# A change to a kernel

A Trainium2 kernel in Tile. Each change is traced through the code before it is run; then its result is given, and at the end why.

## The inputs

From the reference program:

~~~python
D_MODEL = 1024
BATCH = 1
SEQ = 512
DEPTH = 1
DEC_BATCH = 1
DEC_SEQ = 64
PAST_LEN = 1024
CHUNK = 64
D_MIX = D_MODEL
N_HEADS = 8
HEAD_DIM = 64
ATTN_DIM = N_HEADS * HEAD_DIM
IDX_HEADS = 8
IDX_DIM = 64
TOPK_MAX = 256
CONV_DIM = D_MIX - ATTN_DIM
CONV_WIDTH = 31
D_FF = 4 * D_MODEL
Q_BLOCK = CHUNK
EPS = 1e-6
NEG_INF = -1e30
PROJ_SIZES = (ATTN_DIM, ATTN_DIM, ATTN_DIM, IDX_HEADS * IDX_DIM, IDX_DIM, IDX_HEADS, CONV_DIM, CONV_DIM)
PROJ_DIM = int(sum(PROJ_SIZES))
PROJ_SPLITS = tuple(int(v) for v in np.cumsum(PROJ_SIZES)[:-1])
kernel_name = "hybrid_dsa_conformer_stream_step"
_drawn_inputs = setup_inputs
def setup_inputs(seed: int = 0) -> dict:
    key = jax.random.key(seed)
    ks = jax.random.split(key, 24)
    nrm = lambda k, shape, scale: jax.random.normal(k, shape, jnp.float32) * scale
    return {
        "x_prompt": nrm(ks[0], (BATCH, SEQ, D_MODEL), 1.0),
        "x_sample": nrm(ks[1], (DEC_BATCH, DEC_SEQ, D_MODEL), 1.0),
        "c_prompt": nrm(ks[2], (BATCH, D_MODEL), 1.0),
        "c_sample": nrm(ks[3], (DEC_BATCH, D_MODEL), 1.0),
        "cache_k": nrm(ks[4], (DEPTH, DEC_BATCH, PAST_LEN, N_HEADS, HEAD_DIM), 1.0),
        "cache_v": nrm(ks[5], (DEPTH, DEC_BATCH, PAST_LEN, N_HEADS, HEAD_DIM), 1.0),
        "cache_kidx": nrm(ks[6], (DEPTH, DEC_BATCH, PAST_LEN, IDX_DIM), 1.0),
        "state_conv": nrm(ks[7], (DEPTH, DEC_BATCH, CONV_WIDTH - 1, CONV_DIM), 0.5),
        "w_ada": nrm(ks[8], (DEPTH, D_MODEL, 6 * D_MODEL), 0.5 * D_MODEL ** -0.5),
        "b_ada": nrm(ks[9], (DEPTH, 6 * D_MODEL), 0.02),
        "norm1_g": 1.0 + nrm(ks[10], (DEPTH, D_MODEL), 0.02),
        "w_in": nrm(ks[11], (DEPTH, D_MODEL, PROJ_DIM), D_MODEL ** -0.5),
        "conv_w": nrm(ks[12], (DEPTH, CONV_WIDTH, CONV_DIM), CONV_WIDTH ** -0.5),
        "conv_b": nrm(ks[13], (DEPTH, CONV_DIM), 0.02),
        "conv_ln_g": 1.0 + nrm(ks[14], (DEPTH, CONV_DIM), 0.02),
        "conv_ln_b": nrm(ks[15], (DEPTH, CONV_DIM), 0.02),
        "w_out": nrm(ks[16], (DEPTH, D_MIX, D_MODEL), D_MIX ** -0.5),
        "norm2_g": 1.0 + nrm(ks[17], (DEPTH, D_MODEL), 0.02),
        "w_ff1": nrm(ks[18], (DEPTH, D_MODEL, D_FF), D_MODEL ** -0.5),
        "w_ff2": nrm(ks[19], (DEPTH, D_FF, D_MODEL), D_FF ** -0.5),
        "final_g": 1.0 + nrm(ks[20], (D_MODEL,), 0.02),
    }
def setup_inputs(seed=0):
    import zlib
    import numpy as np
    out = dict(_drawn_inputs(seed))
    spreads = {}
    factors = {'cache_k': 3.119,
     'norm1_g': 2.803,
     'conv_b': 8.0,
     'conv_ln_g': 26.945,
     'conv_ln_b': 25.196,
     'norm2_g': 6.245,
     'final_g': 8.379}
    for name, (base, spread) in spreads.items():
        noise = np.random.default_rng([zlib.crc32(name.encode()), seed]).standard_normal(out[name].shape)
        drawn = base * np.exp(spread * noise) if base else spread * noise
        out[name] = __import__('jax').numpy.asarray(drawn.astype(out[name].dtype))
    for name, factor in factors.items():
        out[name] = (out[name] * factor).astype(out[name].dtype)
    return out
~~~

## The kernel

This version passes the check below. Parts that the changes do not touch are left out, as marked.

~~~python
from contextlib import ExitStack
import concourse.bass as bass
import concourse.tile as tile
from concourse import mybir
from concourse._compat import with_exitstack
FT = mybir.dt.float32
FR = mybir.dt.float32r
AF = mybir.ActivationFunctionType
OP = mybir.AluOpType
AX = mybir.AxisListType
D = 1024
NK = 8
SEQ, SAMP = 512, 64
TOK = SEQ + SAMP
HALF = TOK // 2
PAST = 1024
KEYS = PAST + SAMP
FF = 4096
W = 31
HALO = W - 1
UW = HALO + SEQ + HALO + SAMP
CW = UW - HALO
EPS = 1e-6
NEG = -1e30
SENT = -3e38
BIG = 1e33
SLOPES = [2.0 ** -(h + 1) for h in range(8)]
C_QI, C_KI, C_GA, C_GB = 1536, 2048, 2120, 2632
@with_exitstack
def step_kernel(ctx: ExitStack, tc: tile.TileContext, io):
# ... lines 31 to 37 stand in the diff
    ps = ctx.enter_context(tc.tile_pool(name="ps", bufs=1, space=bass.MemoryType.PSUM))
    def bt(shape, dt, name):
        return big.tile(shape, dt, name=name, tag="b")
    def mt(shape, dt, name):
        return med.tile(shape, dt, name=name, tag="m")
    def bank(tag, bufs, shape=(128, 512)):
        return ps.tile(list(shape), FT, name="ps_" + tag, tag=tag, bufs=bufs)
    def p_acc():
        return bank("acc", 3)
    def p_lg():
        return bank("lg", 2)
    def p_tp():
        return bank("tp", 2)
    def p_av():
        return bank("av", 1)
    def f(ap):
        return ap.bitcast(FT)
    def copy_to(eng, out, in_, scale=None):
        if eng is act:
            act.activation(out, in_, AF.Copy, scale=1.0 if scale is None else scale)
        elif scale is None:
            eng.tensor_copy(out, in_)
        else:
            eng.tensor_scalar(out, in_, scale, None, op0=OP.mult)
    def sub(eng, out, a, b):
        eng.tensor_tensor(out, a, b, op=OP.subtract)
    x_p, x_s = io["x_prompt"][0], io["x_sample"][0]
    w_ada, w_in, w_out = io["w_ada"][0], io["w_in"][0], io["w_out"][0]
    w_ff1, w_ff2 = io["w_ff1"][0], io["w_ff2"][0]
    rows = cst.tile([128, 128], FT, name="rows")
    R_C, R_B, R_G1, R_G2, R_CB, R_LG, R_LB, R_N = 0, 16, 64, 72, 80, 84, 88, 92
    for r, ap in ((R_C, io["c_prompt"]), (R_C + 8, io["c_sample"]), (R_B, io["b_ada"]), (R_G1, io["norm1_g"]),
                  (R_G2, io["norm2_g"]), (R_CB, io["conv_b"]), (R_LG, io["conv_ln_g"]), (R_LB, io["conv_ln_b"])):
        n = ap.shape[1] // 128
        nc.sync.dma_start(rows[r:r + n, :], ap.rearrange("o (n c) -> (o n) c", c=128))
    xt = []
    for i in range(5):
        n = 128 if i < 4 else SAMP
# ... lines 76 to 94 stand in the diff
        nc.sync.dma_start(raw[:, :, :nc_], src[r0:r0 + 1024, c0:c0 + nc_].rearrange("(k p) c -> p k c", p=128))
# ... lines 96 to 103 stand in the diff
    ident = cst.tile([128, 128], FT, name="ident")
    par = cst.tile([128, 128], FT, name="par")
    ones = cst.tile([128, 128], FT, name="ones")
    onec = cst.tile([128, 128], FT, name="onec")
    eps = cst.tile([128, 1], FT, name="eps")
    diag = cst.tile([128, 12, 128], FR, name="diag")
    jp = mt([128, 128], FT, "jp")
    pool.iota(jp, pattern=[[1, 128]], base=0, channel_multiplier=-1, allow_small_or_imprecise_dtypes=True)
    dve.tensor_scalar(ident, jp, 0.0, None, op0=OP.is_equal)
# ... lines 113 to 117 left out
    dve.tensor_tensor(par, par, ident, op=OP.add)
# ... lines 119 to 123 left out
    for p in range(4):
        for s in range(2):
            r = slice(64 * s, 64 * s + 64)
            pool.tensor_scalar(diag[r, 8 + p, :], ident[r], -SLOPES[2 * p + s], 1.0, op0=OP.mult, op1=OP.mult)
    cols = cst.tile([128, 128], FT, name="cols")
    t = p_tp()
    pe.transpose(t[:, :R_N], rows[:R_N, :], ident[:R_N, :R_N])
    copy_to(dve, cols[:, :R_N], t[:, :R_N])
    cs = cst.tile([128, NK, 32], FT, name="cs")
    pool.memset(cs, 0.0)
# ... lines 134 to 157 stand in the diff
            m = mod[:, which, s, :]
# ... lines 159 to 215 stand in the diff
        return pool
    def evac_stack(dst, scale):
        def go(j, t, cs_):
            A, B = slice(0, 64), slice(64, 128)
            p = t[:, :HALF]
            copy_to(act, dst[A, 0, cs_], p[A], scale)
            copy_to(act, dst[B, 1, cs_], p[B], scale)
            for o, s, hi in ((dst[B, 0, cs_], A, dst[A, 0, cs_]), (dst[A, 1, cs_], B, dst[B, 1, cs_])):
                if scale is None:
                    sub(dve, o, p[s], f(hi))
                else:
                    dve.scalar_tensor_tensor(o, p[s], scale, f(hi), op0=OP.mult, op1=OP.subtract)
        return go
    kiw = bt([128, 2, TOK], FT, "kiw")
    kip = bt([128, 2, TOK], FR, "kip")
    def evac_ki(j, t, cs_):
        A, B = slice(0, 64), slice(64, 128)
        p = t[:, :HALF]
        copy_to(dve, kiw[:72, 0, cs_], p[:72])
        copy_to(act, kip[A, 0, cs_], p[A])
        copy_to(act, kip[B, 0, cs_], p[A])
        sub(dve, kip[A, 1, cs_], p[A], f(kip[A, 0, cs_]))
# ... lines 238 to 252 stand in the diff
    for b in range(2):
        t = p_tp()
        for c in range(4):
            pe.transpose(t[:, 128 * c:128 * c + 128], ckr[:, 4 * b + c].rearrange("p a d -> p (a d)"), ident)
        r = slice(512 * b, 512 * b + 512)
        copy_to(act, kic[0][:, r], t)
        sub(dve, kic[1][:, r], t, f(kic[0][:, r]))
    kiwt = cst.tile([128, 5, 72], FT, name="kiwt")
    t = p_tp()
    for i in range(5):
        n = 128 if i < 4 else SAMP
# ... lines 264 to 271 stand in the diff
    wss = cst.tile([128, 4], FT, name="wss")
    wv = kiwt[:SAMP, 4, 64:72].rearrange("p (a s) -> p a s", s=2)
    for s in range(2):
        dve.tensor_scalar(wss[64 * s:64 * s + 64, :], wv[:, :, s], C8, None, op0=OP.mult)
    NKEY = [128, 256, 384, 512]
    score = [None] + [cst.tile([128, NKEY[i]], FT, name=f"score{i}") for i in (1, 2, 3)]
    dm = [cst.tile([128, NKEY[i]], FR, name=f"dm{i}") for i in range(4)]
# ... lines 279 to 294 left out
    for p in range(4):
# ... lines 296 to 302 left out
            act.activation(r[:, a:b], t[:, :b - a], AF.Relu)
        if p == 0:
            dve.tensor_scalar(sacc, r, wss[:, 0:1], None, op0=OP.mult)
        else:
            dve.scalar_tensor_tensor(sacc, r, wss[:, p:p + 1], sacc, op0=OP.mult, op1=OP.add)
    sful = bt([128, KEYS], FT, "sful")
    for c, (a, b) in enumerate(CH):
# ... lines 310 to 318 stand in the diff
        pool.iota(d, pattern=[[-1, n]], base=128 * i, channel_multiplier=1, allow_small_or_imprecise_dtypes=True)
        act.activation(d, d, AF.Abs)
# ... lines 321 to 369 stand in the diff
    cw = cst.tile([128, W, 4], FT, name="cw")
    t = p_tp()
    pe.transpose(t[:, :124], cw_rows[:124], ident[:124, :124])
    copy_to(act, cw.rearrange("p w c -> p (w c)"), t[:, :124])
    scr = mt([128, 512], FT, "scr")
    nc.sync.dma_start(scr[:HALO], io["state_conv"][0, 0])
    t = p_tp()
    for c in range(4):
        pe.transpose(t[:, 32 * c:32 * c + HALO], scr[:HALO, 128 * c:128 * c + 128], ident[:HALO, :HALO])
    hal = cst.tile([128, 4, 32], FT, name="hal")
    copy_to(act, hal[:, :, :HALO], t[:, :128].rearrange("p (c x) -> p c x", x=32)[:, :, :HALO])
    cso = bt([HALO, 2, 512], FT, "cso")
    def tok_ranges(j):
        if j == 0:
            return ((0, HALF, HALO),)
# ... lines 385 to 391 stand in the diff
            act.activation(sig[:, 0, cs_], t[:, :HALF], AF.Sigmoid)
        def evac_ga(j, t, cs_):
            for a, b, o in tok_ranges(j):
                dve.tensor_tensor(u[c][:, o:o + b - a], t[:, a:b], sig[:, 0, HALF * j + a:HALF * j + b], op=OP.mult)
# ... lines 396 to 423 stand in the diff
    ksn = cst.tile([128, 4, 2, SAMP], FR, name="ksn")
    skv = cst.tile([64, 2, 512], FT, name="skv")
    st = {}
    def qkv(p):
        qs = bt([128, 2, TOK], FR, "qstack")
        kn = bt([128, 2, TOK], FR, "knat")
        kv = bt([128, 2, TOK], FT, "kvf")
        def evac_k(j, t, cs_):
            copy_to(act, kn[:, 0, cs_], t[:, :HALF])
            sub(dve, kn[:, 1, cs_], t[:, :HALF], f(kn[:, 0, cs_]))
            copy_to(dve, kv[:, 0, cs_], t[:, :HALF])
        def evac_v(j, t, cs_):
            copy_to(act, kv[:, 1, cs_], t[:, :HALF])
# ... lines 437 to 443 stand in the diff
            d = bt([128, 2, SEQ], FR, "kdup")
            for r in range(2):
                nc.gpsimd.dma_start(d[64 * r:64 * r + 64], kn[64 * s:64 * s + 64, :, :SEQ])
            kd.append(d)
        pool.tensor_scalar(ksn[:, p], f(kn[:, :, S]), 1.0, 1.0, op0=OP.mult, op1=OP.mult)
        for dst, src in ((qbd[A, p, 0, 0:64], qs[A, 0, S]), (qbd[A, p, 1, 0:64], qs[B, 0, S]),
# ... lines 450 to 455 stand in the diff
            t = p_tp()
            for i in range(4):
                pe.transpose(t[:, 128 * i:128 * i + 128], kv[:, z, 128 * i:128 * i + 128], ident)
# ... lines 459 to 465 stand in the diff
        st[p] = (qs, kd, tok[1])
    def softmax(tiles, pt, rows_n=128):
        n_t = len(tiles)
        m = sml.tile([128, 8], FT, name="mx", tag="mx")
        for c, (t, n, o) in enumerate(tiles):
            dve.tensor_reduce(m[:, c:c + 1], t[:, :n], axis=AX.X, op=OP.max, negate=n_t == 1)
        if n_t > 1:
            dve.tensor_reduce(m[:, 3:4], m[:, :n_t], axis=AX.X, op=OP.max, negate=True)
        nm = m[:, 0:1] if n_t == 1 else m[:, 3:4]
# ... lines 475 to 481 left out
    def attn_prompt(p):
        qs, kd, vt = st[p]
        av = p_av()
        for i in range(4):
            n = NKEY[i]
            pts = []
            for s in range(2):
                t = p_lg()
                lhs = qs[:, s, 128 * i:128 * i + 128]
                pe.matmul(t[:, :n], lhsT=lhs, rhs=kd[s][:, 0, :n], start=True, stop=False)
                pe.matmul(t[:, :n], lhsT=lhs, rhs=kd[s][:, 1, :n], start=False, stop=False)
                pe.matmul(t[:, :n], lhsT=diag[:, 2 * p + s, :], rhs=dm[i], start=False, stop=True)
                pt = mt([128, 512], FT, "prob")
                softmax([(t, n, 0)], pt)
                t2 = p_tp()
                for c in range(i + 1):
                    pe.transpose(t2[:, 128 * c:128 * c + 128], pt[:, 128 * c:128 * c + 128], ident)
# ... lines 499 to 504 stand in the diff
                              rhs=pts[s][:, 128 * c:128 * c + 128], start=c == 0, stop=c == i, tile_position=(0, 64 * s),
# ... lines 506 to 511 stand in the diff
        cv = bt([128, 8, 128], FT, "cv")
        nc.sync.dma_start(cv, io["cache_v"][0, 0].rearrange("(i p) h d -> p i (h d)", p=128)[:, :, 128 * p:128 * p + 128])
        kT = [bt([128, 1024], FR, "kTs") for _ in range(2)]
        for b in range(2):
            t = p_tp()
            for c in range(4):
                pe.transpose(t[:, 128 * c:128 * c + 128], ck[:, 4 * b + c], ident)
# ... lines 519 to 524 stand in the diff
            n = b - a
            kk = [kT[z][:, a:b] for z in range(2)] if c < 2 else [ksn[:, p, z] for z in range(2)]
            for x, (ql, kl) in enumerate(((0, 0), (0, 1), (1, 0))):
                pe.matmul(t[:, :n], lhsT=qbd[:, p, ql], rhs=kk[kl], start=x == 0, stop=False)
            pe.matmul(t[:, :n], lhsT=diag[:, 8 + p, :], rhs=dms[:, a:b], start=False, stop=True)
# ... lines 530 to 535 stand in the diff
            w = 4 if b < 2 else 1
            n = 128 if b < 2 else 64
            for c in range(w):
                o = 512 * b + 128 * c
                pe.transpose(t[:n, 128 * c:128 * c + 128], pt[:, o:o + n], ident)
            copy_to(act if b else dve, pT[:n, 4 * b:4 * b + w].rearrange("p c q -> p (c q)"), t[:n, :128 * w])
        av = p_av()
        for c in range(9):
            for s in range(2):
                n = 128 if c < 8 else 64
                lhs = cv[:, c, 64 * s:64 * s + 64] if c < 8 else skv[:, 1, 128 * p + 64 * s:128 * p + 64 * s + 64]
                pe.matmul(av[64 * s:64 * s + 64, :64], lhsT=lhs, rhs=pT[:n, c, 64 * s:64 * s + 64],
# ... lines 548 to 582 stand in the diff
        pool.tensor_tensor(sm, sm, yc[2], op=OP.add)
        pool.tensor_tensor(sm, sm, yc[3], op=OP.add)
        YR = ((0, SEQ, 0), (SEQ, TOK, SEQ + HALO))
        mean = [p_av(), p_tp()]
        for (a, b, o), t in zip(YR, mean):
            pe.matmul(t[:, :b - a], lhsT=onec, rhs=sm[:, o:o + b - a], start=True, stop=True)
        xc = [bt([128, 2, TOK], FT, "xc") for _ in range(4)]
        for c in range(4):
            for (a, b, o), t in zip(YR, mean):
                sub(dve, xc[c][:, 0, a:b], yc[c][:, o:o + b - a], t[:, :b - a])
            act.activation(xc[c][:, 1], xc[c][:, 0], AF.Square)
        s2 = bt([128, 2, TOK], FT, "s2")
        pool.tensor_tensor(s2[:, 0], xc[0][:, 1], xc[1][:, 1], op=OP.add)
        pool.tensor_tensor(s2[:, 0], s2[:, 0], xc[2][:, 1], op=OP.add)
        pool.tensor_tensor(s2[:, 0], s2[:, 0], xc[3][:, 1], op=OP.add)
        bcast_rstd(s2[:, 0], 1.0 / 512.0, s2[:, 1])
        for c in range(4):
            m = bt([128, 2, TOK], FR, "mix")
            dve.tensor_tensor(xc[c][:, 0], xc[c][:, 0], s2[:, 1], op=OP.mult)
            act.activation(xc[c][:, 1], xc[c][:, 0], AF.Silu, bias=cols[:, R_LB + c:R_LB + c + 1],
                           scale=cols[:, R_LG + c:R_LG + c + 1])
# ... lines 604 to 615 stand in the diff
    for kk in range(4):
        t = bt([128, 2, TOK], FT, "x1")
# ... lines 618 to 636 stand in the diff
        n = bt([128, 2, TOK], FT, "xn")
        dve.tensor_tensor(n[:, 0], x1[k // 2][:, k % 2], s2[:, 1], op=OP.mult)
        h2.append(modulate(n[:, 0], k, SC2, SH2))
    NP_ = 4
    KP = FF // 128 // NP_
    for part in range(NP_):
        act2 = []
        for m in range(KP):
            a = bt([128, 2, TOK], FR, "a")
            r = bt([128, 2, TOK], FT, "r")
            def evac(j, t, cs_, a=a, r=r):
                act.activation(r[:, 0, cs_], t[:, :HALF], AF.Relu)
                dve.tensor_tensor(r[:, 1, cs_], r[:, 0, cs_], r[:, 0, cs_], op=OP.mult)
                copy_to(act, a[:, 0, cs_], r[:, 1, cs_])
                sub(dve, a[:, 1, cs_], r[:, 1, cs_], f(a[:, 0, cs_]))
# ... lines 652 to 654 left out
        for m in range(NK):
# ... lines 656 to 659 left out
            xm = x1[m // 2][:, m % 2]
            for j in range(2):
                t = p_acc()
                cs_ = slice(HALF * j, HALF * j + HALF)
                for k in range(KP):
                    hi, lo, _ = ws[k // 8]
# ... lines 666 to 675 left out
    for i in range(5):
        n = 128 if i < 4 else SAMP
        y = bt([128, D], FT, "y")
        for b in range(2):
# ... lines 680 to 684 left out
            junk = mt([128, 512], FT, "junk2")
# ... lines 686 to 698 left out
def kernel(**inputs):
# ... lines 700 to 703 left out
    arrays, io = {}, {}
    for name in _INS:
# ... lines 706 to 709 left out
        io[name] = nc.dram_tensor(name, a.shape, mybir.dt.from_np(a.dtype), kind="ExternalInput").ap()
    for name, shape in _OUTS:
        io[name] = nc.dram_tensor(name, shape, FT, kind="ExternalOutput").ap()
# ... lines 713 to 716 left out
~~~

## The check

Each version is built for the chip and then run in the instruction-level simulator with its race detector on. The run must end, and the outputs must be finite and agree with the reference within bounds. A version can fail by a data race, a semaphore race, a deadlock, NaN or inf, wrong values, a read of memory that it has not written, or a refusal by the build. The simulator fills memory that was never written with NaN and refuses most reads of bytes that still belong to an earlier tile. Tile gives a tile its slot at its first write; tiles of one tag take their slots in the order in which the code first writes them, while other ready work may be reordered; a deadlock over slots is found when the kernel is built.

## Change 1, to the kernel above

~~~diff
--- before.py
+++ after.py
@@ -31,7 +31,7 @@
     nc = tc.nc
     act, dve, pool, pe = nc.scalar, nc.vector, nc.gpsimd, nc.tensor
     cst = ctx.enter_context(tc.tile_pool(name="cst", bufs=1))
-    big = ctx.enter_context(tc.tile_pool(name="big", bufs=25))
+    big = ctx.enter_context(tc.tile_pool(name="big", bufs=24))
     wgt = ctx.enter_context(tc.tile_pool(name="wgt", bufs=2))
     med = ctx.enter_context(tc.tile_pool(name="med", bufs=8))
     sml = ctx.enter_context(tc.tile_pool(name="sml", bufs=8))
@@ -76,19 +76,16 @@
         t = bt([128, D], FT, "xtok")
         nc.sync.dma_start(t[:n], x_p[128 * i:128 * i + 128] if i < 4 else x_s)
         xt.append((t, n))
-    ada = {}
-    def load_ada(g):
+    def load_block(b):
         tiles = []
-        for k in range(NK):
-            pair = []
-            for s in range(2):
-                t = bt([128, 1024], FT, "ada")
-                c0 = 2048 * g + 1024 * s
-                nc.sync.dma_start(t, w_ada[128 * k:128 * k + 128, c0:c0 + 1024])
-                pair.append(t)
-            tiles.append(pair)
-        ada[g] = tiles
-    load_ada(0)
+        for v in range(2):
+            for kh in range(2):
+                t = bt([128, 4, 256], FT, "ada")
+                c0 = 1024 * v + 256 * b
+                nc.sync.dma_start(t, w_ada[512 * kh:512 * kh + 512, c0:c0 + 256].rearrange("(k p) c -> p k c", p=128))
+                tiles.append(t)
+        return tiles
+    ada = [load_block(0)]
     wraw = {}
     def load_w(name, src, r0, c0, nc_=128):
         raw = wgt.tile([128, NK, 128], FT, name="wraw", tag="wraw", bufs=3)
@@ -96,8 +93,8 @@
         wraw[name] = (raw, nc_)
     def split_w(name, hi_eng, lo_eng):
         raw, n = wraw.pop(name)
-        hi = wgt.tile([128, NK, 128], FR, name="whi", tag="whi", bufs=2)
-        lo = wgt.tile([128, NK, 128], FR, name="wlo", tag="wlo", bufs=2)
+        hi = wgt.tile([128, NK, 128], FR, name="whi", tag="whi", bufs=3)
+        lo = wgt.tile([128, NK, 128], FR, name="wlo", tag="wlo", bufs=3)
         copy_to(hi_eng, hi[:, :, :n], raw[:, :, :n])
         sub(lo_eng, lo[:, :, :n], raw[:, :, :n], f(hi[:, :, :n]))
         return hi, lo, n
@@ -134,24 +131,55 @@
     for s in range(2):
         act.activation(cs[:, :, s], cols[:, R_C + 8 * s:R_C + 8 * s + 8], AF.Silu)
     mod = cst.tile([128, 6, 2, 8], FT, name="mod")
+    sel = cst.tile([128, 2, 2], FT, name="sel")
+    iv = ident.rearrange("p (v h x) -> p v h x", h=2, x=32)
+    dve.tensor_tensor(sel, iv[:, :, 0, 0:2], iv[:, :, 1, 0:2], op=OP.add)
+    def mod_block(b):
+        t = p_tp()
+        for kk in range(4):
+            for v in range(2):
+                for kh in range(2):
+                    r = 32 * (2 * v + kh)
+                    pe.matmul(t[r:r + 32, :256], lhsT=cs[:, 4 * kh + kk, :], rhs=ada[b][2 * v + kh][:, kk, :],
+                              start=kk == 0, stop=kk == 3, tile_position=(0, r))
+        m = mt([128, 512], FT, "modrow")
+        copy_to(act, m[:, :256], t[:, :256])
+        t = p_tp()
+        for c in range(2):
+            pe.matmul(t[:, 4 * c:4 * c + 4], lhsT=m[:, 128 * c:128 * c + 128], rhs=sel, start=True, stop=True)
+        r = slice(2 * b, 2 * b + 2)
+        src = t[:, :8].rearrange("p (c v s) -> p v s c", v=2, s=2)
+        for v in range(2):
+            bias = cols[:, None, R_B + 8 * v + 2 * b:R_B + 8 * v + 2 * b + 2].to_broadcast([128, 2, 2])
+            dve.tensor_tensor(mod[:, v, :, r], src[:, v], bias, op=OP.add)
+        g = cols[:, None, R_G1 + 2 * b:R_G1 + 2 * b + 2].to_broadcast([128, 2, 2])
+        dve.scalar_tensor_tensor(mod[:, 1, :, r], mod[:, 1, :, r], 1.0, g, op0=OP.add, op1=OP.mult)
     def mod_group(g):
         t = p_av()
         for k in range(NK):
-            for j in range(4):
-                pe.matmul(t[32 * j:32 * j + 32, :], lhsT=cs[:, k, :], rhs=ada[g][k][j // 2][:, 512 * (j % 2):512 * (j % 2) + 512],
-                          start=k == 0, stop=k == NK - 1, tile_position=(0, 32 * j))
+            for hf in range(2):
+                a = bt([128, 1024], FT, "ada2")
+                c0 = 2048 * g + 1024 * hf
+                nc.sync.dma_start(a, w_ada[128 * k:128 * k + 128, c0:c0 + 1024])
+                for jj in range(2):
+                    r = 32 * (2 * hf + jj)
+                    pe.matmul(t[r:r + 32, :], lhsT=cs[:, k, :], rhs=a[:, 512 * jj:512 * jj + 512],
+                              start=k == 0, stop=k == NK - 1, tile_position=(0, r))
+            yield
         m = mt([128, 512], FT, "modrow")
         copy_to(act, m, t)
         t = p_tp()
+        seln = ident.rearrange("p (j x) -> p j x", x=32)[:, :, 0:2]
         for c in range(4):
-            pe.transpose(t[:, 128 * c:128 * c + 128], m[:, 128 * c:128 * c + 128], ident)
-        tv = t.rearrange("p (c j s) -> p c j s", j=4, s=32)
+            pe.matmul(t[:, 8 * c:8 * c + 8], lhsT=m[:, 128 * c:128 * c + 128], rhs=seln, start=True, stop=True)
+        tv = t[:, :32].rearrange("p (c j s) -> p c j s", j=4, s=2)
         for v in range(2):
             for s in range(2):
                 dst = mod[:, 2 * g + v, s, :].rearrange("p (j c) -> p j c", c=4)
                 src = tv[:, :, 2 * v:2 * v + 2, s].rearrange("p c j -> p j c")
                 bias = cols[:, R_B + 16 * g + 8 * v:R_B + 16 * g + 8 * v + 8].rearrange("p (j c) -> p j c", c=4)
                 dve.tensor_tensor(dst, src, bias, op=OP.add)
+        yield
     SH1, SC1, G1, SH2, SC2, G2 = range(6)
     def mod_scale(which, grow):
         for s in range(2):
@@ -159,57 +187,63 @@
             dve.scalar_tensor_tensor(m, m, 1.0, cols[:, grow:grow + 8], op0=OP.add, op1=OP.mult)
     xraw_d = tc.dram_tile([4, 128, 2, TOK], FT, name="xraw_d")
     ssq = cst.tile([128, 8], FT, name="ssq")
-    xhat = []
+    pool.memset(ssq, 1.0)
     for i, (t, n) in enumerate(xt):
         junk = bt([128, D], FT, "junk")
         act.activation(junk[:n], t[:n], AF.Square, accum_out=ssq[:n, i:i + 1])
-        act.activation(ssq[:n, i:i + 1], ssq[:n, i:i + 1], AF.Sqrt, bias=eps[:n], scale=1.0 / D)
-        dve.reciprocal(ssq[:n, i:i + 1], ssq[:n, i:i + 1])
-        dve.tensor_scalar(junk[:n], t[:n], ssq[:n, i:i + 1], None, op0=OP.mult)
-        xhat.append((junk, n))
-    def transpose_x(tiles, k, dst, eng):
-        ta, tb = p_tp(), p_lg()
-        for i, (t, n) in enumerate(tiles):
-            o = ta[:, 128 * i:128 * i + 128] if i < 4 else tb[:, :n]
-            pe.transpose(o, t[:n, 128 * k:128 * k + 128], ident[:n, :n])
-        copy_to(eng, dst[:, :SEQ], ta)
-        copy_to(eng, dst[:, SEQ:], tb[:, :SAMP])
+    def spread(r, dst):
+        dg = bt([128, 5, 128], FT, "dg")
+        dve.tensor_tensor(dg, ident[:, None, :].to_broadcast([128, 5, 128]), r[:, :, None].to_broadcast([128, 5, 128]), op=OP.mult)
+        ta, tb = p_av(), p_tp()
+        pe.matmul(ta, lhsT=ones, rhs=dg[:, :4, :], start=True, stop=True)
+        pe.matmul(tb[:, :SAMP], lhsT=ones, rhs=dg[:, 4, :SAMP], start=True, stop=True)
+        copy_to(act, dst[:, :SEQ], ta)
+        copy_to(act, dst[:, SEQ:TOK], tb[:, :SAMP])
+    def rstd_of(ss, scale):
+        act.activation(ss[:, :5], ss[:, :5], AF.Sqrt, bias=eps, scale=scale)
+        dve.reciprocal(ss[:, :5], ss[:, :5])
+        return ss[:, :5]
+    rbc = bt([128, 2, TOK], FT, "rbc")
+    spread(rstd_of(ssq, 1.0 / D), rbc[:, 0])
     xht = []
     for kk in range(4):
-        t2 = bt([128, 2, TOK], FT, "xht")
+        raw = bt([128, 2, TOK], FT, "xrt")
         for s in range(2):
-            transpose_x(xhat, 2 * kk + s, t2[:, s], act if s else dve)
-        xht.append(t2)
-    for kk in range(4):
-        t2 = bt([128, 2, TOK], FT, "xrt")
+            k = 2 * kk + s
+            ta, tb = p_tp(), p_lg()
+            for i, (t, n) in enumerate(xt):
+                o = ta[:, 128 * i:128 * i + 128] if i < 4 else tb[:, :n]
+                pe.transpose(o, t[:n, 128 * k:128 * k + 128], ident[:n, :n])
+            copy_to(act if s else dve, raw[:, s, :SEQ], ta)
+            copy_to(act if s else dve, raw[:, s, SEQ:], tb[:, :SAMP])
+        hat = bt([128, 2, TOK], FT, "xht")
         for s in range(2):
-            transpose_x(xt, 2 * kk + s, t2[:, s], act if s else dve)
-        nc.gpsimd.dma_start(xraw_d[kk], t2)
-    mod_group(0)
-    mod_scale(SC1, R_G1)
+            dve.tensor_tensor(hat[:, s], raw[:, s], rbc[:, 0], op=OP.mult)
+        nc.sync.dma_start(xraw_d[kk], raw)
+        xht.append(hat)
     hT = []
     def modulate(src, k, sc, sh):
         h = bt([128, 2, TOK], FR, "h")
-        full = bt([128, 2, TOK], FT, "hfull")
+        full = bt([128, TOK], FT, "hfull")
         for s, r in ((0, slice(0, SEQ)), (1, slice(SEQ, TOK))):
             a, b = mod[:, sc, s, k:k + 1], mod[:, sh, s, k:k + 1]
-            dve.tensor_scalar(full[:, 0, r], src[:, r], a, b, op0=OP.mult, op1=OP.add)
-        copy_to(act, h[:, 0, :], full[:, 0, :])
-        sub(dve, h[:, 1, :], full[:, 0, :], f(h[:, 0, :]))
+            act.activation(h[:, 0, r], src[:, r], AF.Identity, scale=a, bias=b)
+            pool.tensor_scalar(full[:, r], src[:, r], a, b, op0=OP.mult, op1=OP.add)
+        sub(dve, h[:, 1, :], full, f(h[:, 0, :]))
         return h
-    for k in range(NK):
-        hT.append(modulate(xht[k // 2][:, k % 2], k, SC1, SH1))
-    def mtile(name, src, evac, hi_eng, lo_eng, accs=None, n_k=NK):
+    def mm3(t, n, w, src, k, cs_, first, last):
+        hi, lo = w
+        pe.matmul(t[:n, :HALF], lhsT=hi, rhs=src[:, 0, cs_], start=first, stop=False)
+        pe.matmul(t[:n, :HALF], lhsT=hi, rhs=src[:, 1, cs_], start=False, stop=False)
+        pe.matmul(t[:n, :HALF], lhsT=lo, rhs=src[:, 0, cs_], start=False, stop=last)
+    JS = (slice(0, HALF), slice(HALF, TOK))
+    def mtile(name, src, evac, hi_eng, lo_eng):
         hi, lo, n = split_w(name, hi_eng, lo_eng)
         for j in range(2):
             t = p_acc()
-            cs_ = slice(HALF * j, HALF * j + HALF)
             for k in range(NK):
-                first, last = k == 0, k == NK - 1
-                pe.matmul(t[:n, :HALF], lhsT=hi[:, k, :n], rhs=src[k][:, 0, cs_], start=first, stop=False)
-                pe.matmul(t[:n, :HALF], lhsT=hi[:, k, :n], rhs=src[k][:, 1, cs_], start=False, stop=False)
-                pe.matmul(t[:n, :HALF], lhsT=lo[:, k, :n], rhs=src[k][:, 0, cs_], start=False, stop=last)
-            evac(j, t, cs_)
+                mm3(t, n, (hi[:, k, :n], lo[:, k, :n]), src[k], k, JS[j], k == 0, k == NK - 1)
+            evac(j, t, JS[j])
     lo_sel = [0]
     def lo_engine():
         lo_sel[0] += 1
@@ -238,15 +272,32 @@
         sub(dve, kip[B, 1, cs_], p[A], f(kip[A, 0, cs_]))
     qi = [bt([128, 2, TOK], FR, "qstack") for _ in range(4)]
     load_w("ki", w_in, 0, C_KI, 72)
-    for p in range(4):
+    for p in range(2):
+        load_w(f"qi{p}", w_in, 0, C_QI + 128 * p)
+    for b in (1, 2, 3):
+        ada.append(load_block(b))
+    first = [("ki", evac_ki), ("qi0", evac_stack(qi[0], None)), ("qi1", evac_stack(qi[1], None))]
+    fw = [split_w(nm, act, pool) for nm, _ in first]
+    banks = [p_acc(), p_acc(), p_acc(), p_lg(), p_lg(), p_av()]
+    for b in range(4):
+        mod_block(b)
+        for k in (2 * b, 2 * b + 1):
+            hT.append(modulate(xht[k // 2][:, k % 2], k, SC1, SH1))
+            for m in range(3):
+                hi, lo, n = fw[m]
+                for j in range(2):
+                    mm3(banks[2 * m + j], n, (hi[:, k, :n], lo[:, k, :n]), hT[k], k, JS[j], k == 0, k == NK - 1)
+    for m in range(3):
+        for j in range(2):
+            first[m][1](j, banks[2 * m + j], JS[j])
+    for p in range(2, 4):
         load_w(f"qi{p}", w_in, 0, C_QI + 128 * p)
     ckr = bt([128, 8, 2, 64], FT, "ckr")
     for s in range(2):
         nc.sync.dma_start(ckr[:, :, s, :], io["cache_kidx"][0, 0].rearrange("(n p) d -> p n d", p=128))
-    mtile("ki", hT, evac_ki, act, lo_engine())
-    for p in range(4):
-        mtile(f"qi{p}", hT, evac_stack(qi[p], None), act, lo_engine())
     qis = cst.tile([128, 4, 2, SAMP], FR, name="qis")
+    for p in range(2, 4):
+        mtile(f"qi{p}", hT, evac_stack(qi[p], None), act, pool)
     for p in range(4):
         pool.tensor_scalar(qis[:, p], f(qi[p][:, :, SEQ:TOK]), 1.0, 1.0, op0=OP.mult, op1=OP.mult)
     kic = [bt([128, 1024], FR, "kic") for _ in range(2)]
@@ -264,8 +315,8 @@
         pe.transpose(t[:n, 72 * i:72 * i + 72], kiw[:72, 0, 128 * i:128 * i + n], ident[:72, :72])
     copy_to(act, kiwt[:, :4, :], t[:, :288].rearrange("p (i c) -> p i c", c=72))
     copy_to(act, kiwt[:SAMP, 4, :], t[:SAMP, 288:360])
-    nc.gpsimd.dma_start(io["kidx_prompt"][0, 0].rearrange("(i p) d -> p i d", p=128), kiwt[:, :4, :64])
-    nc.gpsimd.dma_start(io["kidx_sample"][0, 0], kiwt[:SAMP, 4, :64])
+    nc.sync.dma_start(io["kidx_prompt"][0, 0].rearrange("(i p) d -> p i d", p=128), kiwt[:, :4, :64])
+    nc.sync.dma_start(io["kidx_sample"][0, 0], kiwt[:SAMP, 4, :64])
     wsc = cst.tile([128, 4, 8], FT, name="wsc")
     C8 = float(__import__("numpy").float32(8 ** -0.5)) * 0.125
     dve.tensor_scalar(wsc, kiwt[:, :4, 64:72], C8, None, op0=OP.mult)
@@ -310,9 +361,6 @@
         t = p_lg() if c < 2 else p_tp()
         pe.matmul(t[:, :b - a], lhsT=par, rhs=sacc[:, a:b], start=True, stop=True)
         copy_to(act, sful[:, a:b], t[:, :b - a])
-    swork = bt([128, KEYS // 2], FT, "swork")
-    copy_to(act, swork[0:64], sful[0:64, :544])
-    copy_to(act, swork[64:128], sful[64:128, 544:])
     def distance(i):
         n = NKEY[i]
         d = mt([128, 512], FT, "dist")[:, :n]
@@ -321,49 +369,66 @@
         return d
     copy_to(act, dm[0], distance(0))
     pool.memset(dm[0][0:64, 64:128].bitcast(FT), BIG)
-    def topk_rounds(i, lo, hi):
-        for _ in range(lo, hi):
-            m8 = sml.tile([128, 8], FT, name="m8", tag="m8")
-            dve.max(m8, score[i])
-            dve.match_replace(score[i], m8, score[i], SENT)
+    def topk_prompt():
+        for _ in range(16):
+            for i in (1, 2, 3):
+                m8 = sml.tile([128, 8], FT, name="m8", tag="m8")
+                dve.max(m8, score[i])
+                dve.match_replace(score[i], m8, score[i], SENT)
+            yield
     def mask_prompt(i):
         n = NKEY[i]
         pen = mt([128, 512], FT, "pen")
         dve.tensor_scalar(pen[:, :n], score[i], SENT, BIG, op0=OP.not_equal, op1=OP.mult)
         dve.tensor_tensor(dm[i], pen[:, :n], distance(i), op=OP.add)
-    lst = cst.tile([128, 256], FT, name="lst")
-    def topk_sample(lo, hi):
-        for r in range(lo, hi):
-            dve.max(lst[:, 8 * r:8 * r + 8], swork)
-            if r < 31:
-                dve.match_replace(swork, lst[:, 8 * r:8 * r + 8], swork, SENT)
     dms = bt([128, KEYS], FR, "dms")
-    def mask_sample():
-        oth = mt([128, 256], FT, "oth")
-        nc.gpsimd.dma_start(oth[0:64], lst[64:128])
-        nc.gpsimd.dma_start(oth[64:128], lst[0:64])
-        e = mt([128, 257], FT, "merge")
-        dve.tensor_tensor(e[:, :255], lst[:, :255], oth[:, 254::-1], op=OP.min)
-        copy_to(dve, e[:, 255:256], lst[:, 255:256])
-        copy_to(dve, e[:, 256:257], oth[:, 255:256])
-        th = sml.tile([128, 4], FT, name="th", tag="th")
-        dve.tensor_reduce(th[:, 0:1], e, axis=AX.X, op=OP.max)
-        gt = bt([128, KEYS], FT, "gt")
-        eq = bt([128, KEYS], FT, "eq")
-        cum = bt([128, KEYS], FT, "cum")
-        dve.tensor_scalar(gt, sful, th[:, 0:1], 0.0, op0=OP.is_gt, op1=OP.add, accum_out=th[:, 1:2])
-        dve.tensor_scalar(eq, sful, th[:, 0:1], None, op0=OP.is_equal)
-        dve.tensor_scalar(th[:, 2:3], th[:, 1:2], -1.0, 256.0, op0=OP.mult, op1=OP.add)
+    I32 = mybir.dt.int32
+    bits = cst.tile([128, 32], I32, name="bits")
+    for b in range(31):
+        pool.memset(bits[:, b:b + 1], 1 << b)
+    def topk_sample():
+        K = 256
+        sg = cst.tile([128, 16], FT, name="sg")
+        sgi = sg.bitcast(I32)
+        sig, lim, kk, t, cand, cnt, tmp, up, th = (sg[:, i:i + 1] for i in range(9))
+        y = bt([128, KEYS], FT, "ymag")
+        jk = bt([128, KEYS], FT, "jk")
+        dve.tensor_scalar(jk, sful, 0.0, 0.0, op0=OP.is_ge, op1=OP.add, accum_out=cnt)
+        dve.tensor_scalar(sig, cnt, float(K), 2.0, op0=OP.is_ge, op1=OP.mult)
+        dve.tensor_scalar(sig, sig, -1.0, None, op0=OP.add)
+        dve.tensor_scalar(lim, sig, float(KEYS + 1 - 2 * K + 0), -1.0, op0=OP.mult, op1=OP.add)
+        dve.tensor_scalar(kk, lim, -0.5, KEYS / 2.0, op0=OP.mult, op1=OP.add)
+        dve.tensor_scalar(y, sful, sig, None, op0=OP.mult)
+        dve.memset(sgi[:, 3:4], 0)
+        yield
+        for b in range(30, -1, -1):
+            dve.tensor_tensor(sgi[:, 4:5], sgi[:, 3:4], bits[:, b:b + 1], op=OP.bitwise_or)
+            act.activation(jk, y, AF.Sign, bias=cand, scale=-1.0, accum_out=cnt)
+            dve.scalar_tensor_tensor(tmp, cnt, lim, cand, op0=OP.is_le, op1=OP.mult)
+            dve.tensor_tensor(t, t, tmp, op=OP.max)
+            yield
+        dve.scalar_tensor_tensor(up, t, 0.7 * 2.0 ** -23, t, op0=OP.mult, op1=OP.add)
+        dve.tensor_scalar(jk, y, up, 0.0, op0=OP.is_ge, op1=OP.add, accum_out=cnt)
+        dve.scalar_tensor_tensor(tmp, cnt, kk, up, op0=OP.is_ge, op1=OP.mult)
+        dve.tensor_tensor(t, t, tmp, op=OP.max)
+        dve.tensor_tensor(th, t, sig, op=OP.mult)
+        yield
+        gt, eq, cum = y, jk, bt([128, KEYS], FT, "cum")
+        dve.tensor_scalar(gt, sful, th, 0.0, op0=OP.is_gt, op1=OP.add, accum_out=cnt)
+        dve.tensor_scalar(eq, sful, th, None, op0=OP.is_equal)
+        dve.tensor_scalar(cnt, cnt, -1.0, float(K), op0=OP.mult, op1=OP.add)
+        yield
         dve.tensor_tensor_scan(cum, eq, eq, 0.0, op0=OP.add, op1=OP.bypass)
-        dve.scalar_tensor_tensor(eq, cum, th[:, 2:3], eq, op0=OP.is_le, op1=OP.mult)
+        dve.scalar_tensor_tensor(eq, cum, cnt, eq, op0=OP.is_le, op1=OP.mult)
+        yield
         dve.tensor_tensor(gt, gt, eq, op=OP.add)
         dve.tensor_scalar(gt, gt, -BIG, BIG, op0=OP.mult, op1=OP.add)
-        sd = bt([128, KEYS], FT, "sdist")
         for s in range(2):
-            pool.iota(sd[64 * s:64 * s + 64], pattern=[[-1, KEYS]], base=PAST, channel_multiplier=1,
+            pool.iota(cum[64 * s:64 * s + 64], pattern=[[-1, KEYS]], base=PAST, channel_multiplier=1,
                       allow_small_or_imprecise_dtypes=True)
-        act.activation(sd, sd, AF.Abs)
-        dve.tensor_tensor(dms, gt, sd, op=OP.add)
+        act.activation(cum, cum, AF.Abs)
+        dve.tensor_tensor(dms, gt, cum, op=OP.add)
+        yield
     u = {}
     cw_rows = mt([128, 128], FT, "cw_rows")
     nc.sync.dma_start(cw_rows[:124], io["conv_w"][0].rearrange("w (c p) -> (w c) p", p=128))
@@ -385,7 +450,9 @@
         return ((0, SEQ - HALF, HALO + HALF), (SEQ - HALF, HALF, 2 * HALO + SEQ))
     def glu(c):
         sig = bt([128, 2, TOK], FT, "sig")
-        u[c] = med.tile([128, UW], FT, name="u", tag="u", bufs=2)
+        if c % 2 == 0:
+            u[c] = bt([128, 2, UW], FT, "u")
+            u[c], u[c + 1] = u[c][:, 0], u[c][:, 1]
         pool.memset(u[c][:, :HALO], 0.0)
         pool.tensor_scalar(u[c][:, HALO + SEQ:HALO + SEQ + HALO], hal[:, c, :HALO], 1.0, 1.0, op0=OP.mult, op1=OP.mult)
         def evac_gb(j, t, cs_):
@@ -396,28 +463,38 @@
         load_w(f"gb{c}", w_in, 0, C_GB + 128 * c)
         load_w(f"ga{c}", w_in, 0, C_GA + 128 * c)
         mtile(f"gb{c}", hT, evac_gb, act, lo_engine())
+        yield
         mtile(f"ga{c}", hT, evac_ga, act, lo_engine())
         t = p_tp()
         for s, o in enumerate((SEQ, SEQ + HALO + SAMP)):
             pe.transpose(t[:HALO, 128 * s:128 * s + 128], u[c][:, o:o + HALO], ident)
         copy_to(act, cso[:, :, 128 * c:128 * c + 128], t[:HALO, :256].rearrange("p (s x) -> p s x", s=2))
+        yield
     yc2 = [bt([128, 2, CW], FT, "yc") for _ in range(2)]
     yc = [yc2[c // 2][:, c % 2] for c in range(4)]
-    def conv_taps(c, lo, hi):
-        for j in range(lo, hi):
-            src = u[c][:, j:j + CW]
-            if j == 0:
-                dve.tensor_scalar(yc[c], src, cw[:, 0, c:c + 1], cols[:, R_CB + c:R_CB + c + 1], op0=OP.mult, op1=OP.add)
-            else:
-                dve.scalar_tensor_tensor(yc[c], src, cw[:, j, c:c + 1], yc[c], op0=OP.mult, op1=OP.add)
+    def conv_taps():
+        for c in range(4):
+            for j in range(W):
+                src = u[c][:, j:j + CW]
+                if j == 0:
+                    dve.tensor_scalar(yc[c], src, cw[:, 0, c:c + 1], cols[:, R_CB + c:R_CB + c + 1], op0=OP.mult, op1=OP.add)
+                else:
+                    dve.scalar_tensor_tensor(yc[c], src, cw[:, j, c:c + 1], yc[c], op0=OP.mult, op1=OP.add)
+                yield
+    def pump(g, n):
+        for _ in range(n):
+            next(g, None)
+    tkp, tks, cvt = topk_prompt(), topk_sample(), conv_taps()
+    for c in range(4):
+        for _ in glu(c):
+            pump(tkp, 2)
+            pump(tks, 4)
+    pump(tkp, 99)
     for i in (1, 2, 3):
-        topk_rounds(i, 0, 16)
         mask_prompt(i)
-    for c in range(4):
-        glu(c)
-        conv_taps(c, 0, W)
-    nc.gpsimd.dma_start(io["conv_prompt"][0, 0], cso[:, 0])
-    nc.gpsimd.dma_start(io["conv_sample"][0, 0], cso[:, 1])
+    pump(tks, 99)
+    nc.sync.dma_start(io["conv_prompt"][0, 0], cso[:, 0])
+    nc.sync.dma_start(io["conv_sample"][0, 0], cso[:, 1])
     mixT = [bt([128, 2, TOK], FR, "mix") for _ in range(4)]
     qbd = cst.tile([128, 4, 2, 128], FR, name="qbd")
     pool.memset(qbd.bitcast(FT), 0.0)
@@ -437,7 +514,9 @@
         for nm, c0 in (("q", 0), ("k", 512), ("v", 1024)):
             load_w(f"{nm}{p}", w_in, 0, c0 + 128 * p)
         mtile(f"q{p}", hT, evac_stack(qs, 0.125), act, lo_engine())
+        yield
         mtile(f"k{p}", hT, evac_k, act, lo_engine())
+        yield
         A, B, S = slice(0, 64), slice(64, 128), slice(SEQ, TOK)
         kd = []
         for s in range(2):
@@ -450,6 +529,7 @@
                          (qbd[B, p, 0, 64:128], qs[B, 1, S]), (qbd[B, p, 1, 64:128], qs[A, 1, S])):
             copy_to(act, dst, f(src))
         mtile(f"v{p}", hT, evac_v, act, lo_engine())
+        yield
         tok = []
         tb = p_tp()
         for z in range(2):
@@ -459,7 +539,7 @@
             m = mt([128, 4, 128], FT, "kvtok")
             copy_to(act, m.rearrange("p i c -> p (i c)"), t)
             name = ("k_prompt", "v_prompt")[z]
-            nc.gpsimd.dma_start(io[name][0, 0].rearrange("(i p) h d -> p i (h d)", p=128)[:, :, 128 * p:128 * p + 128], m)
+            nc.sync.dma_start(io[name][0, 0].rearrange("(i p) h d -> p i (h d)", p=128)[:, :, 128 * p:128 * p + 128], m)
             tok.append(m)
             pe.transpose(tb[:SAMP, 128 * z:128 * z + 128], kv[:, z, S], ident)
         copy_to(act, skv[:, :, 128 * p:128 * p + 128], tb[:SAMP, :256].rearrange("p (z c) -> p z c", z=2))
@@ -499,6 +579,7 @@
                 pT = mt([128, 512], FT, "probT")
                 copy_to(act if s else dve, pT[:, :n], t2[:, :n])
                 pts.append(pT)
+            yield
             for c in range(i + 1):
                 for s in range(2):
                     pe.matmul(av[64 * s:64 * s + 64, 128 * i:128 * i + 128], lhsT=vt[:, c, 64 * s:64 * s + 64],
@@ -506,6 +587,7 @@
                               skip_group_check=True)
         copy_to(act, mixT[p][:, 0, :SEQ], av)
         sub(dve, mixT[p][:, 1, :SEQ], av, f(mixT[p][:, 0, :SEQ]))
+        yield
     def attn_sample(p):
         ck = bt([128, 8, 128], FT, "ck")
         nc.sync.dma_start(ck, io["cache_k"][0, 0].rearrange("(i p) h d -> p i (h d)", p=128)[:, :, 128 * p:128 * p + 128])
@@ -519,6 +601,7 @@
             r = slice(512 * b, 512 * b + 512)
             copy_to(act, kT[0][:, r], t)
             sub(dve, kT[1][:, r], t, f(kT[0][:, r]))
+        yield
         tiles = []
         for c, (a, b) in enumerate(CH):
             t = p_lg() if c < 2 else p_tp()
@@ -530,6 +613,7 @@
             tiles.append((t, n, a))
         pt = bt([128, KEYS], FT, "sprob")
         softmax(tiles, pt)
+        yield
         pT = bt([128, 9, 128], FT, "sprobT")
         for b in range(3):
             t = p_tp()
@@ -548,35 +632,35 @@
                           start=c == 0, stop=c == 8, tile_position=(0, 64 * s), skip_group_check=True)
         copy_to(act, mixT[p][:, 0, SEQ:], av[:, :64])
         sub(dve, mixT[p][:, 1, SEQ:], av[:, :64], f(mixT[p][:, 0, SEQ:]))
+        yield
+    def chain(*gs):
+        for g in gs:
+            yield from g
+    fill = iter(())
+    mg = chain(mod_group(1), mod_group(2))
     for p in range(4):
-        qkv(p)
-        attn_prompt(p)
-        topk_sample(8 * p, 8 * p + 8)
-    nc.gpsimd.dma_start(io["k_sample"][0, 0].rearrange("t h d -> t (h d)"), skv[:, 0])
-    nc.gpsimd.dma_start(io["v_sample"][0, 0].rearrange("t h d -> t (h d)"), skv[:, 1])
-    mask_sample()
-    for p in range(4):
-        attn_sample(p)
+        for _ in qkv(p):
+            pump(cvt, 7)
+            pump(fill, 3)
+            pump(mg, 1)
+        pump(fill, 99)
+        fill = chain(attn_prompt(p), attn_sample(p))
+    for _ in fill:
+        pump(cvt, 5)
+    pump(cvt, 999)
+    pump(mg, 99)
+    mod_scale(SC2, R_G2)
+    nc.sync.dma_start(io["k_sample"][0, 0].rearrange("t h d -> t (h d)"), skv[:, 0])
+    nc.sync.dma_start(io["v_sample"][0, 0].rearrange("t h d -> t (h d)"), skv[:, 1])
     def bcast_rstd(acc, scale, dst):
         t = p_av()
+        pe.matmul(t[:, 0:5], lhsT=ones, rhs=ones[:, 0:5], start=True, stop=True)
         for i in range(5):
             n = 128 if i < 4 else SAMP
             pe.matmul(t[:n, i:i + 1], lhsT=acc[:, 128 * i:128 * i + n], rhs=ones[:, 0:1], start=True, stop=True)
         r = sml.tile([128, 8], FT, name="rs", tag="rs", bufs=2)
-        for n, cc in ((128, slice(0, 4)), (SAMP, slice(4, 5))):
-            act.activation(r[:n, cc], t[:n, cc], AF.Sqrt, bias=eps[:n], scale=scale)
-            dve.reciprocal(r[:n, cc], r[:n, cc])
-        dg = bt([128, 5, 128], FT, "dg")
-        for i in range(5):
-            n = 128 if i < 4 else SAMP
-            dve.tensor_scalar(dg[:n, i, :n], ident[:n, :n], r[:n, i:i + 1], None, op0=OP.mult)
-        ta, tb = p_av(), p_tp()
-        for i in range(5):
-            n = 128 if i < 4 else SAMP
-            o = ta[:, 128 * i:128 * i + 128] if i < 4 else tb[:, :n]
-            pe.matmul(o, lhsT=ones[:n, :], rhs=dg[:n, i, :n], start=True, stop=True)
-        copy_to(act, dst[:, :SEQ], ta)
-        copy_to(act, dst[:, SEQ:], tb[:, :SAMP])
+        copy_to(dve, r[:, :5], t[:, :5])
+        spread(rstd_of(r, scale), dst)
     def conv_norm():
         sm = bt([128, CW], FT, "csum")
         pool.tensor_tensor(sm, yc[0], yc[1], op=OP.add)
@@ -604,12 +688,6 @@
             copy_to(act, m[:, 0], xc[c][:, 1])
             sub(dve, m[:, 1], xc[c][:, 1], f(m[:, 0]))
             mixT.append(m)
-    conv_norm()
-    load_ada(1)
-    mod_group(1)
-    load_ada(2)
-    mod_group(2)
-    mod_scale(SC2, R_G2)
     def seg(j):
         return ((0, HALF, 0),) if j == 0 else ((0, SEQ - HALF, 0), (SEQ - HALF, HALF, 1))
     x1 = []
@@ -618,19 +696,38 @@
         nc.sync.dma_start(t, xraw_d[kk])
         x1.append(t)
     s2 = bt([128, 2, TOK], FT, "s2x")
-    for m in range(NK):
+    def load_w2(name, src, r0, c0):
+        raw = wgt.tile([128, 4, 256], FT, name="wraw", tag="wraw", bufs=3)
+        nc.sync.dma_start(raw, src[r0:r0 + 512, c0:c0 + 256].rearrange("(k p) c -> p k c", p=128))
+        return raw
+    def residual(t, j, m, g):
         xm = x1[m // 2][:, m % 2]
-        def evac(j, t, cs_, xm=xm, m=m):
-            for a, b, s in seg(j):
-                o = xm[:, HALF * j + a:HALF * j + b]
-                dve.scalar_tensor_tensor(o, t[:, a:b], mod[:, G1, s, m:m + 1], o, op0=OP.mult, op1=OP.add)
-        load_w(f"o{m}", w_out, 0, 128 * m)
-        mtile(f"o{m}", mixT, evac, act, lo_engine())
-        if m == 0:
-            act.activation(s2[:, 0], xm, AF.Square)
-        else:
-            act.activation(s2[:, 1], xm, AF.Square)
-            dve.tensor_tensor(s2[:, 0], s2[:, 0], s2[:, 1], op=OP.add)
+        for a, b, s in seg(j):
+            o = xm[:, HALF * j + a:HALF * j + b]
+            dve.scalar_tensor_tensor(o, t[:, a:b], mod[:, g, s, m:m + 1], o, op0=OP.mult, op1=OP.add)
+    for hf in range(2):
+        for mm in range(4):
+            raw = load_w2("o", w_out, 512 * hf, 256 * mm)
+            hi = wgt.tile([128, 4, 256], FR, name="whi", tag="whi", bufs=3)
+            lo = wgt.tile([128, 4, 256], FR, name="wlo", tag="wlo", bufs=3)
+            copy_to(act, hi, raw)
+            sub(pool, lo, raw, f(hi))
+            for m in (2 * mm, 2 * mm + 1):
+                c = slice(128 * (m % 2), 128 * (m % 2) + 128)
+                for j in range(2):
+                    t = p_acc()
+                    for k in range(4):
+                        mm3(t, 128, (hi[:, k, c], lo[:, k, c]), mixT[4 * hf + k], k, JS[j], k == 0, k == 3)
+                    residual(t, j, m, G1)
+                if hf:
+                    xm = x1[m // 2][:, m % 2]
+                    if m == 0:
+                        act.activation(s2[:, 0], xm, AF.Square)
+                    else:
+                        act.activation(s2[:, 1], xm, AF.Square)
+                        dve.tensor_tensor(s2[:, 0], s2[:, 0], s2[:, 1], op=OP.add)
+        if hf == 0:
+            conv_norm()
     bcast_rstd(s2[:, 0], 1.0 / D, s2[:, 1])
     h2 = []
     for k in range(NK):
~~~

### Trace

**Step 1. The diff in order.**
- Pool `big` (tag "b"): 25 to 24 slots.
- `load_ada` becomes `load_block(b)`, four [128,4,256] "b" tiles; block 0 is loaded early.
- `whi`/`wlo`: 2 to 3 buffers.
- New `sel`, and `mod_block` (two `p_tp` banks, one "m" tile).
- `mod_group` becomes a generator: it streams `ada2` "b" tiles and holds `t = p_av()` across yields.
- RMS norm: `spread`, `rstd_of`, `rbc`; x is transposed once.
- `modulate` uses ACT and Pool; `mm3`; `mtile` loses two arguments.
- The first three projections are accumulated in six banks.
- Several output DMAs move to sync.
- Top-k, sample top-k and conv taps become generators; `lst`, `swork` and `mask_sample` go; `bits` and `sg` are new.
- `u` moves from `med` to "b" as pairs.
- - `qkv`, `attn_prompt`, `attn_sample` become generators; `pump` drives the attention ones inside the loop over `qkv`, and a last loop runs the rest.
- `bcast_rstd` reuses `spread`; the output projection runs in two halves.

**Step 2. Space.** The "b" slot is now sized by `u`: UW = 30+512+30+64 = 636, and 2·636·4 = 5088 B; it was 2·606·4 = 4848 B for `yc`, padded to 4864. 24·5088 = 122112 against 25·4864 = 121600, so +512. `whi` and `wlo` add 8192. `u` leaving `med` gives back 2·2560 = 5120, `lst` 1024, and `th` 8·32 = 256. New small tiles add about 208. The net is about +2.5 KB. The hidden lines hold further tiles (the home of `sacc`, for one), so the total cannot be formed. This stays a modest risk.

**Step 3. Six banks at once.** `banks = [p_acc()×3, p_lg()×2, p_av()]` uses 3+2+1, which are exactly the buffer counts. Meanwhile `mod_block` needs only `p_tp`, with two buffers. Is the earlier `av` user finished? `spread` copies `ta` out to `dst` before any bank is written. Each of the six groups has its own bank, so no `start` clears another group's bits. In `mod_block` the four groups share a bank but sit in quadrants r = 0, 32, 64, 96; the Trainium skill's PSUM page says that groups in different quadrants of one bank are independent. This place holds.

**Step 4. Values of `mod_block`.** Row 32·(2v+kh)+s holds the half-sum kh for vector v and sample s. `load_block` orders tiles as 2v+kh, with rows 512·kh+128·kk, against `cs[:, 4*kh+kk]`: consistent. `sel[p,v,s]` is 1 at p = 64v+s and at p = 64v+32+s, so both halves are summed. The output column is 4c+2v+s, read by `"p (c v s) -> p v s c"`. Unused `cs` columns are zeroed by `pool.memset(cs, 0.0)`. Closed.

**Step 5. Unwritten rows.** `spread` reads all of `r`, five columns by 128 rows. For x, `pool.memset(ssq, 1.0)` fills column 4, rows 64 to 127. In `bcast_rstd` the matmul of `ones` into `t[:, 0:5]` covers those rows first. Both are defined.

**Step 6. "b" tiles live at the same time, early.** Blocks 0 to 3 of `ada` make 16, plus four `xht` = 20. `h` and `hfull` bring 22 at most, and block 0 is already read by then. Later hT = 8 with `sful`, `cso`, `y`, `jk`, `cum`, `dms`, `sig` and two `u` gives 17. No count reaches 24.

**Step 7. Same count in the driver loop.** At p=3: hT 8, `dms`, one `u`, two `yc`, `qs`, `kn`, `kv`, three `mix`, and `ck`, `cv`, two `kTs` sum to 22. With `ck` done and two `kdup` added it is 23. The slot count alone fits.

**Step 8. The `av` bank in the driver loop.** `p_av` is `bank("av", 1)`: one slot. Who holds it? `mg = chain(mod_group(1), mod_group(2))`, and each step is one k:
`pe.matmul(t[r:r+32, :], ..., start=k == 0, stop=k == NK - 1, ...)` then `yield`. The bank is read only by `copy_to(act, m, t)`, which is reached on the ninth pump.

Pumps of `mg` are one per `qkv` yield, three per p. At p=0, `fill = iter(())` is empty, and `mg` runs k=0, 1, 2. The `av` slot now belongs to mod_group(1), with k=3..7 and the copy still to be written by the code.

**Step 9. The other user.** After p=0, `fill = chain(attn_prompt(0), attn_sample(0))`. At p=1, first yield: `pump(fill, 3)` comes before `pump(mg, 1)`. Fill step 1 does i=0 logits and probabilities, then yields. Step 2 issues `pe.matmul(av[64 * s:...], ...)`, the first write of a second "av" tile. Its slot can be released only after mod_group(1)'s copy, which the code has not yet reached. So this write must wait for instructions that come later.

**Step 10. Can the later instructions overtake?** Tile may reorder other ready work, so the question is whether k=3..7 can run first. For k=3 (the same yield), its `ada2` tiles follow no blocked "b" tile: fill steps 2 and 3 write only "m" tiles, `lg` and `tp` banks. So k=3 can proceed.

Middle trip, p=1 second yield (after the k projection): `pump(fill, 3)` runs steps 4, 5 and 6. Step 5 ends `attn_prompt(0)` with `copy_to(act, mixT[0][:, 0, :SEQ], av)`, the first write of `mixT[0]`, a "b" tile. Only then does `pump(mg, 1)` write k=4's `ada2`, also a "b" tile. First writes in one tag keep code order, so `ada2` for k=4 stands behind `mixT[0]`.

The cycle:
- `mixT[0]` waits for the attention `av` tile;
- that tile waits for the only "av" slot;
- the slot waits for mod_group(1)'s k=4..7 matmuls and copy;
- k=4 waits for its `ada2` tile, which is behind `mixT[0]`.

No slack in "b" breaks it, since the order is the constraint.

**Step 11. A second knot.** "m" has 8 slots. With the `av` matmuls stuck, `vt` and the `probT` tiles of i=0, 1, 2 hold 1+6 = 7. For i=3, `prob` takes the eighth and `probT` has none, so the softmax stops there too. mod_group's own `modrow` is also an "m" tile behind these.

**Step 12. Remaining places.** Conv taps: 12 yields × 7 = 84, then 8 × 5 = 40, total 124 = 4·31, all before `conv_norm`. `fill` has 5+3 = 8 steps against 9 pumps. In the output projection, `mixT[4 + k]` exists because `conv_norm` appends it after hf=0. `bits` columns 0 to 30 are written before use. New DMAs on sync are plain copies.

**Step 13. Weighing.** The wait cycle over the single "av" slot follows from printed lines and holds on every schedule that keeps first writes of a tag in order. The space total is only a possible fault. The forecast is a deadlock, found when the kernel is built: mod_group(1) holds "av" across yields in which `attn_prompt(0)` needs it.

Verdict before the run: it deadlocks (chance of passing: 4 in 100).

### Result

The version deadlocked.

~~~text
DeadlockException: Deadlock detected!
Tile ps_av_2251 (needed by I-2280, InstMatmult from kernel.py::585) is waiting for a slot of tag 'av' of pool 'ps' (bufs=1); all of that tag's slots are held by ps_av_1987.
Tile prob_2450 (needed by I-2453, InstActivation from kernel.py::556) is waiting for a slot of tag 'm' of pool 'med' (bufs=8); all of that tag's slots are held by kvtok_2168, probT_2264, probT_2278, probT_2295, probT_2310, probT_2330, probT_2346, probT_2444.
Tile whi_3348 (needed by I-3350, InstActivation from kernel.py::57) is waiting for a slot of tag 'whi' (without tag= or offset=, a tile's tag is its name) of pool 'wgt' (bufs=3); all of that tag's slots are held by whi_2850, whi_3006, whi_3173.
Tile ps_acc_2882 (needed by I-2883, InstMatmult from kernel.py::236) is waiting for a slot of tag 'acc' of pool 'ps' (bufs=3); all of that tag's slots are held by ps_acc_2680, ps_acc_2709, ps_acc_2854.
Tile wraw_4058 (needed by I-4059, InstDMACopy from kernel.py::701) is waiting for a slot of tag 'wraw' (without tag= or offset=, a tile's tag is its name) of pool 'wgt' (bufs=3); all of that tag's slots are held by wraw_3169, wraw_3171, wraw_3994.
If the tiles on a line above must be live at the same time, raise bufs= for their tag or give some of them another tag.
  line 810, in kernel: with tile.TileContext(nc) as tc:
~~~

## Trying a fix

Steps 8 and 9 found it: `ps_av_1987` is mod_group(1)'s accumulator, kept across yields, and `ps_av_2251` is `attn_prompt(0)`'s tile, waiting for the one "av" slot. `prob_2450` waits behind it. The accumulator needs another bank; "acc" has three, and the attention generators use none.

~~~diff
--- before.py
+++ after.py
@@ -156,5 +156,5 @@
         dve.scalar_tensor_tensor(mod[:, 1, :, r], mod[:, 1, :, r], 1.0, g, op0=OP.add, op1=OP.mult)
     def mod_group(g):
-        t = p_av()
+        t = p_acc()
         for k in range(NK):
             for hf in range(2):
~~~

The attention generators then own "av" alone. `mod_group` holds one "acc" slot, its two groups run in turn, and `mtile` needs only one at a time, so two remain. No bank is added. In the driver loop "b" peaks at 23 of 24, counting one `ada2` at a time; "m" stays below 8. The main risks are the unseen SBUF total and values in the new sample top-k, which the deadlock may have hidden. Chance of passing: 76 in 100.

The patched version passed the check.

The run confirms that moving `mod_group`'s accumulator to "acc" cures the fault for the check, and that the SBUF total and the sample top-k values hold there; the patched version was not run on a chip. The generator and the driver loop stay as the change made them. What is given up is one of three "acc" banks while a group is open, so `mtile` has two to overlap with. No other printed line needs the same repair.

## Why change 1 failed

The rule that decides the case is Tile's: tiles of one tag are first written in code order, and a slot is freed only after its holder's last use. Here that last use stands behind the waiter's own later writes. Before the change `mod_group` was a plain function: its bank was copied out before it returned, and no attention code ran in between.

On a chip. The build stops while the instructions are being ordered, so no program exists and nothing reaches a chip.

The trace in hindsight. The forecast was right, and steps 8 to 10 decided it. Step 11 is false in "`prob` takes the eighth and `probT` has none": `prob` is freed after its transposes and that slot goes to a seventh `probT`; the next `prob` is the blocked tile. Step 10's "write only "m" tiles, `lg` and `tp` banks" is false: those fill steps also write `av`, and `softmax` writes `mx`; the argument stands. Step 7 does not count `ada2`, `sprob` and `sprobT`, but in code order they do not raise its peak of 23: one `ada2` is live at a time, and at p=3 `sprob` comes after the last use of `hT`. Step 2's space doubt came to nothing: the patched version changes no pool size and passed.

To carry over. When a function becomes a generator interleaved with others, check for each tile live across a `yield` whether its tag has a slot for the code pumped in between, and whether the release stands behind first writes, in whatever tag, that wait for that code.
